# A change to a kernel

A Trainium2 kernel in raw Bass. Each change is traced through the code before it is run; then its result is given, and at the end why.

## The inputs

From the reference program:

~~~python
D_MODEL = 1024
BATCH = 1
SEQ = 256
DEPTH = 2
DEC_BATCH = 8
DEC_SEQ = 8
PAST_LEN = 256
PAGE_SIZE = 128
MIX_W = D_MODEL // 2
HG_DK = 128
HG_HEADS = MIX_W // HG_DK
HG_DV = MIX_W // HG_HEADS
HG_CHUNK = 64
NSA_HD = 64
NSA_HEADS = MIX_W // NSA_HD
NSA_KV_HEADS = 2
NSA_GROUP = NSA_HEADS // NSA_KV_HEADS
KV_W = NSA_KV_HEADS * NSA_HD
CMP_BLOCK = 32
CMP_STRIDE = 16
SLC_BLOCK = 64
TOP_N = 16
WINDOW = 512
WIN_QBLOCK = 128
SLC_QBLOCK = 64
ROPE_THETA = 500000.0
ROPE_DIM = NSA_HD // 4
D_FF = ((8 * D_MODEL // 3) + 127) // 128 * 128
CONV_W = 3
N_BRANCH = 2
NORM_EPS = 1e-6
NEG_INF = -1e30
LB_FLOOR = 1e-30
FORCE_SCORE = 1e9
IN_SIZES = (MIX_W, MIX_W, MIX_W, MIX_W, MIX_W, KV_W, KV_W, KV_W, KV_W, KV_W, KV_W, 3 * NSA_HEADS, N_BRANCH * D_MODEL)
kernel_name = 'hgrn2_nsa_convffn_hybrid_step'
~~~

The reference program's inputs, by name, type and shape:

~~~text
x_prompt: float32 [1, 256, 1024]
x_sample: float32 [8, 8, 1024]
cache_cmp_kv: float32 [2, 20, 128, 2, 2, 64]
cache_slc_kv: float32 [2, 20, 128, 2, 2, 64]
cache_win_kv: float32 [2, 8, 256, 2, 2, 64]
state_hgrn: float32 [2, 8, 4, 128, 128]
state_conv: float32 [2, 8, 2, 2816]
page_table: int32 [8, 2]
norm_mix: float32 [2, 1024]
w_in: float32 [2, 1024, 5400]
hg_lower: float32 [2, 512]
hg_norm: float32 [2, 128]
cmp_pe: float32 [2, 2, 32, 64]
cmp_w1: float32 [2, 2, 32, 64, 64]
cmp_w2: float32 [2, 2, 64, 64]
w_branch: float32 [2, 2, 512, 1024]
w_out: float32 [2, 1024, 1024]
norm_ffn: float32 [2, 1024]
w_gate_up: float32 [2, 1024, 5632]
conv_w: float32 [2, 3, 2816]
conv_b: float32 [2, 2816]
w_down: float32 [2, 2816, 1024]
norm_final: float32 [1024]
~~~

## The kernel

This version passes the check below. Parts that the changes do not touch are left out, as marked.

~~~python
from contextlib import ExitStack
import concourse.bass as bass
from concourse import mybir
F32 = mybir.dt.float32
F32R = mybir.dt.float32r
I32 = mybir.dt.int32
ALU = mybir.AluOpType
ACT = mybir.ActivationFunctionType
AX = mybir.AxisListType
P = 128
D, DEPTH, SEQ, NSEQ, STEPS, PAST = 1024, 2, 256, 8, 8, 256
PAGE, NPAGE, POOLN = 128, 2, 20
MIX, HH, HD = 512, 4, 128
# ... lines 14 to 16 left out
T = SEQ + SMP
# ... lines 18 to 20 left out
NCB = 15
NCS = NSEQ + 1
# ... lines 23 to 40 left out
DMAS.update(par=7, cmp=2 * NSEQ, w_nq=KVH * KD, w_kvc=2, w_cmp=4, kv0=4 * NPAGE + 4, kv1=4 * NPAGE + 4, st0=2, st1=2, br0=3,
            br1=3)
# ... lines 43 to 75 left out
def mm_plan():
    out = [("par", "V")] + [(f"hf{h}", "V") for h in range(HH)] + [(f"hq{h}", "V") for h in range(HH)]
    out += [(f"nq{m}", "V") for m in range(4)] + [(f"{x}{i}", "A") for x in ("hi", "kvn", "kvc") for i in range(3)]
# ... lines 79 to 81 left out
    out += [(f"wo{m}", "V") for m in range(KD)]
    for j in range(NJ):
        out += [(f"g{j}", "V"), (f"u{j}", "V")]
    return out + [(f"dn0_{m}", "V") for m in range(4)]
def ax_plan():
# ... lines 87 to 95 stand in the diff
    def scored(n):
        return [(f"sc{n}_{e}", "V") for e in range(4)]
    out += scored(0) + scored(1) + turned(0) + scored(2) + [("ov0", "V")] + turned(1) + [("ov1", "V")] + turned(2)
    out += scored(3) + [("ov2", "V")]
    for hb in range(2):
# ... lines 101 to 123 left out
class Banks:
    def __init__(self, plan, banks, full, emptied, before=None):
        self.no = {name: n for n, (name, _) in enumerate(plan)}
        self.plan, self.banks, self.full, self.emptied, self.before = plan, banks, full, emptied, before
# ... lines 128 to 130 left out
    def filled(self, name):
        return self.full, self.no[name] + 1
    def emptied_at(self, name):
        n = self.no[name]
        who = self.plan[n][1]
        return self.emptied[who], sum(1 for _, e in self.plan[:n + 1] if e == who)
    def vacant(self, name):
        n = self.no[name] - len(self.banks)
        if n >= 0:
            return self.emptied_at(self.plan[n][0])
        if self.before is None:
            return None
        if n + len(self.before.plan) >= 0:
            return self.before.emptied_at(self.before.plan[n][0])
        return self.before.before.emptied_at(self.before.before.plan[n + len(self.before.plan)][0])
class Steps:
    def __init__(self, eng):
        self.eng, self.count, self.last = eng, {}, None
    def up(self, sem):
        self.count[sem.name] = self.count.get(sem.name, 0) + 1
        self.last = (sem, self.count[sem.name])
        return sem, 1
    def settled(self):
# ... lines 154 to 166 stand in the diff
                cv_s):
    ctx = ExitStack()
    with ctx:
        def sb(name, cols, dt=F32):
            return ctx.enter_context(nc.sbuf_tensor(name, [P, cols], dt))
        def sem(name):
            return ctx.enter_context(nc.semaphore(name))
# ... lines 174 to 180 left out
        mixb = sb("mixb", 14592)
# ... lines 182 to 186 left out
        qT = work[:, 1280:2560].rearrange("p (m t) -> p m t", m=4)
        qS = work[:, 2560:2816].rearrange("p (b r s) -> p b r s", b=NSEQ, r=GRP)
        ktn = work[:, 2816:3456].rearrange("p (w t) -> p w t", w=2)
        vc = work[:, 3456:4608].rearrange("p (s g d) -> p s g d", s=NCS, g=2)
# ... lines 191 to 215 left out
        def con(name, rows=P):
            a, b = CONST[name]
            return cst_all[0:rows, a:b]
        ident, ones = con("ident"), con("ones")
        def part(buf, at, cols):
            return buf[:, at:at + cols]
        def heads(at):
            return part(mixb, at, HH * T).rearrange("p (h t) -> p h t", h=HH)
        qH, kH, pH, rH, qL, kL = (heads(1280 * n) for n in range(6))
        sgq, oH = kL, qH
# ... lines 226 to 231 stand in the diff
        krP = part(mixb, 0, HH * 2 * P).rearrange("p (h i d) -> p h i d", h=HH, i=2)
        krS = part(mixb, 14080, HH * P).rearrange("p (h d) -> p h d", h=HH)
        pcA = part(mixb, 6400, 4 * 4 * NCB).rearrange("p (g i r n) -> p g i r n", g=2, i=2, r=GRP)
        pcR = part(mixb, 6400, 4 * 4 * NCB).rearrange("p (x n) -> p x n", n=NCB)
        cmx, csm = part(mixb, 6640, 16), part(mixb, 6656, 16)
        craw = part(mixb, 9984, NCS * 512).rearrange("p (s c) -> p s c", s=NCS)
        sP = part(mixb, 11520, 4 * 512).rearrange("p (c h v) -> p c h v", c=4, h=HH)
        vX = [part(mixb, 13568, 512).rearrange("p (u c) -> p u c", u=2),
              part(mixb, 2304, 5120).rearrange("p (u c) -> p u c", u=2)[:, :, 0:256]]
        sq = part(mixb, 0, KD * T).rearrange("p (k t) -> p k t", k=KD)
# ... lines 242 to 262 left out
        kraw = part(attb, 512, NCS * NCB).rearrange("p (s n) -> p s n", s=NCS)
        kt1, kt2 = (part(attb, 1024 + 256 * n, NCS * NCB).rearrange("p (s n) -> p s n", s=NCS) for n in range(2))
# ... lines 265 to 299 left out
        landed = [sem(f"ring_landed{s}") for s in range(NSLOT)]
        pro_full, pro_x, lb_in, lb_exp = sem("pro_full"), sem("pro_x"), sem("lower_in"), sem("lower_exp")
        xin_in, y_stored = sem("x_in"), sem("y_stored")
        end_full, end_act, end_dve = sem("end_full"), sem("end_emptied_by_act"), sem("end_emptied_by_dve")
        end_h, end_sq, end_ax, end_rs_act = sem("end_h"), sem("end_squares"), sem("end_ax"), sem("end_rs_act")
        end_ax_act, end_ax_dve = sem("end_ax_emptied_by_act"), sem("end_ax_emptied_by_dve")
        end_rs_ready, eps_ready = sem("end_rs_ready"), sem("eps_ready")
        spare, half_read, zeros_ready = sem("spare"), sem("first_half_read"), sem("zeros_ready")
        first_consts_in, consts_in, copied = sem("first_consts_in"), sem("consts_in"), sem("window_copied")
        def lsem(name):
            return [sem(f"{name}_{l}") for l in range(DEPTH)]
        state_stored = [lsem("state_stored0"), lsem("state_stored1")]
        down_read, kv_stored, m_hi = lsem("down_unit_read"), lsem("keys_and_values_stored"), lsem("merged_high")
        m_lo, w_high, w_low = lsem("merged_low_ready"), lsem("weights_high"), lsem("weights_low")
        h_hi, h_lo, stored = lsem("h_high"), lsem("h_low_ready"), lsem("outputs_stored")
        mm_full, mm_act, mm_dve = lsem("mm_full"), lsem("mm_emptied_by_act"), lsem("mm_emptied_by_dve")
        ax_full, ax_act, ax_dve = lsem("ax_full"), lsem("ax_emptied_by_act"), lsem("ax_emptied_by_dve")
        squares, rs_ready, h_ready = lsem("squares"), lsem("rs_ready"), lsem("h_ready")
# ... lines 318 to 324 stand in the diff
        s_ready, sn_ready, sqo_ready = lsem("state_ready"), lsem("new_state"), lsem("o_squares")
        decayed, merged_ready, pre_ready = lsem("state_decayed"), lsem("merged_ready"), lsem("prefix_ready")
        conv_ready, gelu_ready, act_ready = lsem("conv_ready"), lsem("gelu_ready"), lsem("act_ready")
        biased, gated_up, act_hi = lsem("conv_centre"), lsem("act_product"), lsem("act_high")
        cvo_ready = lsem("cvo_ready")
        on_hi, oh_hi, on_ready = sem("on_high"), sem("oh_high"), sem("on_parts_ready")
        dve_step, act_step, pool_step = sem("dve_step"), sem("act_step"), sem("pool_step")
        squares_added, prm_ready = sem("first_squares_added"), sem("params_ready")
        qs_ready, kraw_ready, kc_ready = sem("q_sample_ready"), sem("kcmp_raw_ready"), sem("kcmp_ready")
        cmax_ready, cexp_ready, cscaled = sem("compressed_max"), sem("compressed_exp"), sem("compressed_scaled")
        oh_ready, sums_ready, rso_ready = sem("oh_parts_ready"), sem("o_square_sums"), sem("o_rs")
        oh_raw, glast_ready = sem("oh_raw"), sem("glast_ready")
        PRO = Banks(PRO_PLAN, axb, pro_full, {"V": pro_x})
        MM, AXR = [], []
        for l in range(DEPTH):
            MM.append(Banks(MM_PLAN, mmb, mm_full[l], {"A": mm_act[l], "V": mm_dve[l]}, MM[-1] if l else None))
            AXR.append(Banks(AX_PLAN, axb, ax_full[l], {"A": ax_act[l], "V": ax_dve[l]}, AXR[-1] if l else PRO))
# ... lines 342 to 371 left out
        def _(sp):
# ... lines 373 to 461 left out
            def stores_before(b, lay):
# ... lines 463 to 468 left out
                if b == "w_cmp":
                    sp.wait_ge(*MM[L].emptied_at("kvc2"))
# ... lines 471 to 496 left out
            sp.dma_start(cst_all[:, 0:NFIRST], consts[:, 0:NFIRST]).then_inc(first_consts_in, 16)
# ... lines 498 to 501 left out
            sp.dma_start(pages[0:1, :], page_table.rearrange("b n -> (b n)").unsqueeze(0)).then_inc(consts_in, 16)
# ... lines 503 to 506 left out
            sp.dma_start(cst_all[:, NFIRST:], consts[:, NFIRST:]).then_inc(consts_in, 16)
# ... lines 508 to 539 left out
        def _(pe):
            L = 0
            def begin(R, name):
                w = R.vacant(name)
                if w:
                    pe.wait_ge(*w)
                return R.bank(name)
            def mm(out, lhsT, rhs, start, stop):
                return nc.tensor.matmul(out, lhsT, rhs, start=start, stop=stop)
# ... lines 549 to 708 left out
            def sample_outputs(l):
                for y in range(2):
# ... lines 711 to 724 left out
                    last.then_inc(ax_full[L], 1)
            def state_deltas(h):
                pe.wait_ge(vx_ready[L], h + 1)
                for y in range(2):
                    bank = begin(AXR[L], f"ds{'ab'[y]}{h}")
                    rows = slice(32 * y, 32 * y + 32)
                    mm(bank[:, :], krS[rows, h, :], vX[h % 2][rows], True,
                       True).then_inc(ax_full[L], 1)
            def outputs_turned():
                pe.wait_ge(*AXR[L].emptied_at("os1"))
                for h in range(HH):
# ... lines 736 to 738 left out
                    last.then_inc(ax_full[L], 1)
# ... lines 740 to 750 left out
            def level(kk):
                m = LEVELS[kk]
                pe.wait_ge(ql_ready[L], kk + 1)
                pe.wait_ge(kl_ready[L], kk + 1)
# ... lines 755 to 763 left out
                last.then_inc(ax_full[L], 1)
                if m < STEPS:
# ... lines 766 to 768 left out
                    last.then_inc(ax_full[L], 1)
            def compressed_scores():
                banks = [begin(AXR[L], f"scc{g}") for g in range(KVH)]
                for i in range(2):
                    for r in range(GRP):
                        for g in range(KVH):
# ... lines 775 to 777 left out
                            if i and r == GRP - 1:
                                last.then_inc(ax_full[L], 1)
            def scores(n):
                i, rp = UNITS[n]
                nk = P * (i + 1)
                for rr in range(2):
                    banks = [begin(AXR[L], f"sc{n}_{2 * rr + g}") for g in range(KVH)]
                    for w in range(2):
                        for g in range(KVH):
# ... lines 787 to 789 left out
                            if w:
                                last.then_inc(ax_full[L], 1)
            def turned(n):
# ... lines 793 to 795 left out
                for x in range(2 * (i + 1)):
# ... lines 797 to 800 left out
                    last.then_inc(ax_full[L], 1)
# ... lines 802 to 805 left out
                last.then_inc(ax_full[L], 1)
            def values(n):
                i, rp = UNITS[n]
                bank = begin(AXR[L], f"ov{n}")
                pe.wait_ge(*AXR[L].emptied_at(f"tpc{n}"))
                pe.wait_ge(*AXR[L].emptied_at(f"tp{n}_{2 * i + 1}"))
# ... lines 812 to 821 left out
                last.then_inc(ax_full[L], 1)
            def sample_scores(n, hb, g):
# ... lines 824 to 829 left out
                last.then_inc(ax_full[L], 1)
# ... lines 831 to 837 left out
                last.then_inc(ax_full[L], 1)
            def sample_turned(n):
# ... lines 840 to 844 left out
                last.then_inc(ax_full[L], 1)
# ... lines 846 to 848 left out
                tr(bank[0:NCB, 2 * P:3 * P], pcb[n % 2][:, 0:NCB]).then_inc(ax_full[L], 1)
            def sample_values(n, hb, g):
                sprobT = sprobTs[n % 2]
                bank = begin(AXR[L], f"ov{n}")
                pe.wait_ge(*AXR[L].emptied_at(f"tps{n}"))
                pe.wait_ge(*AXR[L].emptied_at(f"tpn{n}"))
# ... lines 855 to 866 left out
                last.then_inc(ax_full[L], 1)
            def sample_rows_turned(hb):
                bank = begin(AXR[L], f"ovt{hb}")
                pe.wait_ge(*AXR[L].emptied_at(f"ov{5 + 2 * hb}"))
                tr(bank[:, 0:P], orow[:, :]).then_inc(ax_full[L], 1)
            def layer(l):
# ... lines 873 to 898 left out
                token_rows("kvn", KVU, 0)
                level(5)
                token_rows("kvn", KVU, 1)
                level(6)
                for q in range(4, NSEQ):
# ... lines 904 to 913 stand in the diff
                        pe.wait_ge(k_roped[L], 3)
                    for i in range(3):
                        last = tr(bank[:, P * i:P * i + TM[i]], stok[0:TM[i], i, 256 * x:256 * x + P])
                    last.then_inc(ax_full[L], 1)
                rows_turned(NSEQ)
# ... lines 919 to 923 left out
                pe.wait_ge(*AXR[L].emptied_at(f"cc{NSEQ - 1}"))
                pe.wait_ge(*AXR[L].emptied_at("cp"))
# ... lines 926 to 929 left out
                for j in range(16):
                    for v in range(2):
                        rows = cmpT[:, j % 8, 2 * v:2 * v + 2, :, j // 8:j // 8 + NCB].rearrange(
                            "p g s n -> p (g s) n")
                        last = mm(banks[v][64 * v:64 * v + 64, 0:2 * NCS * NCB], w1[:, v, j, :], rows, j == 0, j == 15)
                        if j == 15:
                            last.then_inc(ax_full[L], 1)
                for hb in range(2):
                    bank = begin(AXR[L], f"gsel{hb}")
                    if hb == 0:
                        pe.wait_ge(*MM[L].emptied_at("kvc2"))
                    mm(bank[:, 0:24], con("sel", SMP)[:, P * hb:P * hb + P], gts[0:SMP, 2, :], True,
                       True).then_inc(ax_full[L], 1)
                out_gate(0, l)
                bank = begin(AXR[L], "kcm")
                pe.wait_ge(hid_ready[L], 2)
                w2 = slot("w_cmp")
                for g in range(KVH):
                    last = mm(bank[64 * g:64 * g + 64, 0:NCS * NCB], w2[0:64, 2048:2048 + ND],
                              hid[0:64, g].rearrange("p s n -> p (s n)"), True, True)
                last.then_inc(ax_full[L], 1)
                for n in range(3):
                    bank = begin(AXR[L], f"vc{n}")
                    for y in range(6):
                        q, g = (6 * n + y) // 2, (6 * n + y) % 2
# ... lines 955 to 971 stand in the diff
                compressed_scores()
                scores(0)
                out_gate(1, l)
                scores(1)
                out_gate(2, l)
# ... lines 977 to 988 left out
                for hb in range(2):
                    pe.wait_ge(*landed_at(f"kv{hb}", l))
                    kv = slot(f"kv{hb}").rearrange("p (w s a c) -> p w s a c", w=2, s=4, a=2)
                    for x in range(4):
# ... lines 993 to 996 left out
                        last.then_inc(ax_full[L], 1)
# ... lines 998 to 1002 left out
                    for c in (2 * hb, 2 * hb + 1):
                        bank = begin(AXR[L], f"ds{c}")
                        if c == 0:
                            pe.wait_ge(*AXR[L].emptied_at("krt3"))
                            pe.wait_ge(*AXR[L].emptied_at("krt2"))
# ... lines 1008 to 1011 left out
                        last.then_inc(ax_full[L], 1)
                    if hb == 0:
                        values(3)
                    pe.wait_ge(*AXR[L].emptied_at(f"skt{hb}_3"))
                    pe.wait_ge(*AXR[L].emptied_at(f"skt{hb}_2"))
# ... lines 1017 to 1064 left out
                for u in down_units:
# ... lines 1066 to 1068 left out
                    if u == DNU + 2:
                        pe.wait_ge(glast_ready, L + 1)
                        for c in range(6):
# ... lines 1072 to 1074 left out
                            last.then_inc(ax_full[L], 1)
# ... lines 1076 to 1120 left out
        def _(sc):
# ... lines 1122 to 1130 left out
            def square_of_x(l, k, sem):
# ... lines 1132 to 1134 left out
                A(sq[:, k, :], xT[:, k, :], ACT.Square).then_inc(sem, 1)
# ... lines 1136 to 1148 left out
            def layer(l):
# ... lines 1150 to 1152 left out
                def take(R, name):
                    sc.wait_ge(*R.filled(name))
                    return R.bank(name)
# ... lines 1156 to 1159 left out
                for h in range(HH):
                    sc.wait_ge(*MM[L].emptied_at(f"hf{h}"))
                    A(kH[:, h, :], pH[:, h, :], ACT.Sigmoid, scale=-1.0)
                    A(pH[:, h, :], pH[:, h, :], ACT.Sigmoid).then_inc(*st.up(sig_ready[L]))
# ... lines 1164 to 1412 left out
            for n in range(0, 6, 2):
                R = end_ring(n)
                sc.wait_ge(*R.filled(f"y{n}"))
                half, i = n // 3, n % 3
# ... lines 1417 to 1419 left out
        def _(ve):
# ... lines 1421 to 1442 left out
            for k in range(KD):
                ve.wait_ge(*PRO.filled(f"x{k}"))
                V.tensor_copy(xT[:, k, :], PRO.bank(f"x{k}")[:, 0:T]).then_inc(pro_x, 1)
            ve.wait_ge(*PRO.filled("low"))
# ... lines 1447 to 1452 left out
            def link(ins):
                ins.then_inc(*st.up(dve_step))
                ve.wait_ge(*st.settled())
# ... lines 1456 to 1471 left out
            def layer(l):
                nonlocal L
                L = l
                def link(ins):
                    ins.then_inc(*st.up(dve_step))
                    ve.wait_ge(*st.settled())
                def take(R, name):
                    ve.wait_ge(*R.filled(name))
                    return R.bank(name)
# ... lines 1481 to 1486 left out
                V.tensor_copy(cstT[:, :, :].rearrange("p j c -> p (j c)"), bank[:, 0:16 * NJ]).then_inc(*st.up(ax_dve[L]))
                def level_q(kk):
# ... lines 1489 to 1491 left out
                    if kk >= 2:
                        ve.wait_ge(*AXR[L].filled(f"lvs{kk - 1}" if LEVELS[kk - 1] < STEPS else f"lv{kk - 1}"))
# ... lines 1494 to 1498 left out
                    ve.wait_ge(r_done[L], kk)
# ... lines 1500 to 1511 left out
                def level_take(kk):
# ... lines 1513 to 1515 left out
                    V.copy_predicated(acc[:, 0:2].rearrange("p i h t -> p (i h) t"),
                                      mask.unsqueeze(1).to_broadcast([P, 8, S1]),
                                      bank[:, :].rearrange("p (x t) -> p x t", t=S1)).then_inc(*st.up(ax_dve[L]))
# ... lines 1519 to 1527 left out
                def out_gate(h):
                    ve.wait_ge(sig_ready[L], 2 * HH + h + 1)
# ... lines 1530 to 1533 left out
                def compressed_reduce():
                    neg = con("cneg").rearrange("p (i n) -> p i n", i=2).unsqueeze(2).to_broadcast([P, 2, GRP, NCB])
                    for g in range(KVH):
                        bank = take(AXR[L], f"scc{g}")
                        V.tensor_tensor(pcA[:, g], bank[:, 0:8 * NCB].rearrange("p (i r n) -> p i r n", i=2, r=GRP), neg,
                                        ALU.add).then_inc(*st.up(ax_dve[L]))
                    ve.wait_ge(*st.settled())
                    link(V.tensor_reduce(cmx, pcR, AX.X, ALU.max))
                    V.tensor_tensor(pcR, pcR, cmx.unsqueeze(2).to_broadcast([P, 16, NCB]), ALU.subtract).then_inc(
                        *st.up(cmax_ready))
                def compressed_scale():
# ... lines 1545 to 1553 left out
                    V.tensor_tensor(pcR, pcR, csm.unsqueeze(2).to_broadcast([P, 16, NCB]), ALU.mult).then_inc(
                        *st.up(cscaled))
                def unit_reduce(n):
# ... lines 1557 to 1561 left out
                    for e in range(4):
# ... lines 1563 to 1567 left out
                        last.then_inc(*st.up(ax_dve[L]))
# ... lines 1569 to 1581 left out
                def unit_turned(n):
                    i, rp = UNITS[n]
                    for x in range(1, 2 * (i + 1), 2):
                        bank = take(AXR[L], f"tp{n}_{x}")
                        V.tensor_copy(probT[:, x, :], bank[:, :]).then_inc(*st.up(ax_dve[L]))
                def unit_out(n):
                    i, rp = UNITS[n]
                    bank = take(AXR[L], f"ov{n}")
                    V.tensor_copy(oN[:, 2 * rp:2 * rp + 2, P * i:P * i + P],
                                  bank[:, 0:256].rearrange("p (r q) -> p r q", r=2)).then_inc(*st.up(ax_dve[L]))
                def gates_by_row():
                    for hb in range(2):
                        bank = take(AXR[L], f"gsel{hb}")
                        t3 = gtmp[:, 0:24].rearrange("p (x r) -> p x r", r=GRP)
                        V.tensor_tensor(t3, bank[:, 0:24].rearrange("p (x r) -> p x r", r=GRP),
                                        con("rrow").unsqueeze(1).to_broadcast([P, 6, GRP]), ALU.mult).then_inc(
                                            *st.up(ax_dve[L]))
                        ve.wait_ge(*st.settled())
                        link(V.tensor_reduce(gsel[:, hb, :], t3, AX.X, ALU.add))
                link(V.memset(acc[:, :, :, :], 0.0))
# ... lines 1602 to 1605 left out
                def forget(h):
                    ve.wait_ge(sig_ready[L], h + 1)
                    V.tensor_scalar(pH[:, h, :], pH[:, h, :], lbl[:, 4 + h:5 + h], lbl[:, h:h + 1], ALU.mult, ALU.add)
# ... lines 1609 to 1611 left out
                    bank = take(MM[L], f"hq{h}")
                    V.tensor_tensor(qH[:, h, :], bank[:, 0:T], rs[:, 0:T], ALU.mult).then_inc(*st.up(mm_dve[L]))
                def query(h):
                    ve.wait_ge(sig_ready[L], HH + h + 1)
                    V.scalar_tensor_tensor(qH[:, h, :], qH[:, h, :], HD ** -0.5, sgq[:, h, :], ALU.mult,
                                           ALU.mult).then_inc(*st.up(mul_ready[L]))
# ... lines 1618 to 1623 stand in the diff
                        forget(h - 1)
                    if h % 2:
                        split(2 + h // 2, l)
                for h in range(HH):
                    query_in(h)
                    if h == 1:
                        bank = take(AXR[L], "rst")
                        V.tensor_copy(rsc[:, 4:6], bank[:, 0:2])
                        V.tensor_copy(rsc[0:SMP, 6:7], bank[0:SMP, 2:3]).then_inc(*st.up(ax_dve[L]))
# ... lines 1633 to 1642 left out
                for kk in range(len(LEVELS)):
                    if kk > 1:
                        level_q(kk)
                    if kk < 2:
                        raw_query(kk)
                    if kk == 2:
                        raw_query(2)
                        split(HIU, l)
# ... lines 1651 to 1656 stand in the diff
                            V.scalar_tensor_tensor(hT[:, k, :], xT[:, k, :], prm[:, k:k + 1], rs[:, 0:T], ALU.mult,
                                                   ALU.mult).then_inc(*st.up(h_ready[L]))
                            if k == 1:
                                level_take(kk)
                    else:
# ... lines 1662 to 1680 stand in the diff
                    bank = take(AXR[L], f"krt{h}")
                    V.tensor_copy(krP[:, h].rearrange("p i d -> p (i d)"), bank[:, 0:256])
                    V.tensor_copy(krS[0:SMP, h, :], bank[0:SMP, 256:384]).then_inc(*st.up(ax_dve[L]))
                compressed_reduce()
                unit_reduce(0)
# ... lines 1686 to 1703 left out
                def sample_rows_out(hb):
                    bank = take(AXR[L], f"ovt{hb}")
                    t0 = SEQ + 4 * STEPS * hb
                    V.tensor_copy(oN[:, :, t0:t0 + 4 * STEPS].rearrange("p r (b s) -> p b r s", b=4),
                                  bank[:, 0:P].rearrange("p (b r s) -> p b r s", b=4, r=GRP)).then_inc(*st.up(ax_dve[L]))
                for hb in range(2):
                    for x in (1, 3) if hb else ():
                        bank = take(AXR[L], f"skt{hb}_{x}")
                        V.tensor_copy(kvT[:, x // 2, 2 * (x % 2):2 * (x % 2) + 2, :].rearrange("p b t -> p (b t)"),
                                      bank[:, :]).then_inc(*st.up(ax_dve[L]))
# ... lines 1714 to 1717 left out
                    for c in (2 * hb, 2 * hb + 1):
# ... lines 1719 to 1728 left out
                        ve.sem_inc(*st.up(ax_dve[L]))
# ... lines 1730 to 1760 left out
                    def sample_row(n, g):
                        bank = take(AXR[L], f"ov{n}")
                        V.tensor_copy(orow[:, ND * g:ND * g + ND], bank[:, 0:ND]).then_inc(*st.up(ax_dve[L]))
# ... lines 1764 to 1774 left out
                def low(out, in_, high, sem):
                    V.tensor_tensor(out, in_, high.bitcast(F32), ALU.subtract).then_inc(*st.up(sem))
# ... lines 1777 to 1781 left out
                def output_rows(x, name):
                    bank = take(AXR[L], name)
                    rms = smb[1][:, 4 * x:4 * x + 4]
                    V.tensor_tensor(oX[x], bank[:, :].rearrange("p (h v) -> p h v", h=HH),
                                    rms.unsqueeze(2).to_broadcast([P, HH, HD]), ALU.mult).then_inc(*st.up(ax_dve[L]))
                def new_states(h):
                    ve.wait_ge(decayed[L], h + 1)
                    s0 = slot(f"st{h // 2}")[:, 0:2048].rearrange("p (h b v) -> p h b v", h=2, b=NSEQ)[:, h % 2]
                    for y in range(2):
                        bank = take(AXR[L], f"ds{'ab'[y]}{h}")
                        V.tensor_tensor(s0[:, 4 * y:4 * y + 4, :], bank[:, :].rearrange("p (b v) -> p b v", b=4),
                                        s0[:, 4 * y:4 * y + 4, :], ALU.add).then_inc(*st.up(ax_dve[L]))
                    ve.wait_ge(*st.settled())
                    ve.sem_inc(*st.up(sn_ready[L]))
                def outputs_gated(h):
# ... lines 1797 to 1799 left out
                    V.scalar_tensor_tensor(oH[:, h, SEQ:T].rearrange("p (b s) -> p b s", s=STEPS),
                                           bank[:, SEQ:512].rearrange("p (b q) -> p b q", q=32)[:, :, 0:STEPS], gain,
                                           gH[:, h, SEQ:T].rearrange("p (b s) -> p b s", s=STEPS), ALU.mult,
                                           ALU.mult).then_inc(*st.up(ax_dve[L]))
                ve.wait_ge(h_hi[L], 1)
                ve.wait_ge(*MM[L].filled("mgb3"))
# ... lines 1806 to 1827 left out
                def gated(y, n):
                    for m in range(4 * n, 4 * n + 4):
                        ve.wait_ge(*MM[L].emptied_at(f"mgb{m}"))
                        bank = take(AXR[L], f"br{'ab'[y]}{m}")
                        buf = mgs[:, m % MGB, :] if y else merged[:, m, :]
                        V.tensor_tensor(buf, bank[:, 0:T], buf, ALU.mult).then_inc(*st.up(ax_dve[L]))
# ... lines 1834 to 1853 left out
                for m in range(KD):
                    bank = take(MM[L], f"wo{m}")
                    V.tensor_tensor(xT[:, m, :], xT[:, m, :], bank[:, 0:T], ALU.add).then_inc(*st.up(x_ready[L]))
# ... lines 1857 to 1899 left out
                for u in range(DNU + 2, len(SPLIT)):
                    if u == DNU + 3:
                        for n in range(6):
# ... lines 1903 to 1906 left out
                            ve.sem_inc(*st.up(ax_dve[L]))
                    split(u, l)
                    if u == DNU + 10:
                        for m in range(4):
                            bank = take(MM[L], f"dn0_{m}")
                            V.tensor_tensor(xT[:, m, :], xT[:, m, :], bank[:, 0:T], ALU.add).then_inc(*st.up(x_ready[L]))
# ... lines 1913 to 1918 left out
                for k in range(KD + 1):
                    if 4 <= k < KD:
                        bank = take(AXR[L], f"dn1_{k - 4}")
                        V.tensor_tensor(xT[:, k, :], xT[:, k, :], bank[:, 0:T], ALU.add).then_inc(*st.up(x_ready[L]))
# ... lines 1923 to 1928 left out
                    if 4 <= k < KD:
                        ve.wait_ge(*x_tile(nxt, k))
                        ve.sem_inc(*st.up(ax_dve[L]))
# ... lines 1932 to 1938 left out
            for n in range(1, 6, 2):
                R = end_ring(n)
                ve.wait_ge(*R.filled(f"y{n}"))
                half, i = n // 3, n % 3
# ... lines 1943 to 1945 left out
        def _(po):
# ... lines 1947 to 1949 left out
            def layer(l):
                nonlocal L
                L = l
                def link(ins):
                    ins.then_inc(*st.up(pool_step))
                    po.wait_ge(*st.settled())
                def squares_up_to_added(ready):
                    for m in range(1, NADD):
                        po.wait_ge(ready, m + 1)
# ... lines 1959 to 1963 left out
                if l == 0:
                    po.wait_ge(consts_in, 32)
                po.wait_ge(*AXR[L].filled("norm1"))
                link(G.memset(rH[:, :, :], 1.0))
                po.wait_ge(mul_ready[L], 2 * HH)
                po.sem_inc(*st.up(kl_ready[L]))
                for kk in range(1, len(LEVELS)):
                    m = LEVELS[kk]
                    if m == 1:
                        po.sem_inc(*st.up(kl_ready[L]))
                    else:
                        if m > 2:
                            po.wait_ge(*AXR[L].filled(f"lvs{kk - 1}" if LEVELS[kk - 1] < STEPS else f"lv{kk - 1}"))
# ... lines 1977 to 1979 left out
                    po.wait_ge(*st.settled())
                    if kk > 1:
                        po.wait_ge(p_done[L], kk - 1)
# ... lines 1983 to 1987 left out
                    else:
# ... lines 1989 to 1993 left out
                        link(last)
                    po.sem_inc(*st.up(r_done[L]))
                for i in range(3):
                    n = TM[i]
                    po.wait_ge(*MM[L].emptied_at(f"kvn{i}"))
                    for w in range(2):
                        x = stok[0:n, i, 256 * w:256 * w + P].rearrange("p (g d) -> p g d", g=2)[:, :, 0:16]
                        tc, ts = (rtmp[0:n, 64 * y:64 * y + 32].rearrange("p (g d) -> p g d", g=2) for y in range(2))
                        a, b = CONST["cosk"]
                        link(G.tensor_tensor(tc, x, cst_all[0:n, a + 16 * i:a + 16 * i + 16].unsqueeze(1).to_broadcast(
                            [n, 2, 16]), ALU.mult))
                        a, b = CONST["sink"]
                        link(G.tensor_tensor(ts, x, cst_all[0:n, a + 16 * i:a + 16 * i + 16].unsqueeze(1).to_broadcast(
                            [n, 2, 16]), ALU.mult))
                        link(G.tensor_tensor(x[:, :, 0:8], tc[:, :, 0:8], ts[:, :, 8:16], ALU.subtract))
                        link(G.tensor_tensor(x[:, :, 8:16], ts[:, :, 0:8], tc[:, :, 8:16], ALU.add))
                    po.sem_inc(*st.up(k_roped[L]))
                po.wait_ge(*AXR[L].filled(f"lv{len(LEVELS) - 1}"))
                G.tensor_tensor(kL[:, :, :], kH[:, :, :], rH[:, :, :], ALU.mult).then_inc(*st.up(kl_ready[L]))
# ... lines 2013 to 2019 stand in the diff
                po.wait_ge(*MM[L].emptied_at("hi2"))
                def values_by_sequence(h):
                    if h >= 2:
                        po.wait_ge(*AXR[L].filled(f"dsb{h - 2}"))
                    v = vH[0:SMP, 2, P * h:P * h + P].unsqueeze(1).unsqueeze(1).to_broadcast([SMP, 2, 2, P])
                    own = con("seqrow", SMP).rearrange("p (u b) -> p u b", u=2).unsqueeze(3).to_broadcast([SMP, 2, 2, P])
                    G.tensor_tensor(vX[h % 2][0:SMP].rearrange("p u (b v) -> p u b v", b=2), v, own,
                                    ALU.mult).then_inc(*st.up(vx_ready[L]))
                def decay(h):
# ... lines 2029 to 2034 stand in the diff
                decay(0)
                decay(1)
                values_by_sequence(2)
                decay(2)
                values_by_sequence(3)
                decay(3)
                for m in range(KD):
                    po.wait_ge(*AXR[L].emptied_at(f"bra{m}"))
                    G.tensor_tensor(merged[:, m, :], merged[:, m, :], mgs[:, m % MGB, :], ALU.add).then_inc(
                        *st.up(merged_ready[L]))
                squares_up_to_added(squares_x[L])
                po.wait_ge(*MM[L].filled("wo7"))
                for n in range(2):
                    G.memset(gext[n][:, 0:2], 0.0)
                for j in range(NJ + 1):
                    gx = gext[j % 2]
                    if j < NJ:
                        if j >= 2:
                            po.wait_ge(conv_ready[L], j - 1)
                        G.tensor_copy(gx[:, 2 + SEQ:GX].rearrange("p (b s) -> p b s", b=NSEQ)[:, :, 0:2],
                                      cstT[:, j, :].rearrange("p (b w) -> p b w", b=NSEQ)).then_inc(*st.up(pre_ready[L]))
                    if j:
                        gp = gext[(j - 1) % 2]
                        po.wait_ge(*MM[L].emptied_at(f"g{j - 1}"))
                        G.tensor_copy(glast[:, j - 1, 0:2], gp[:, SEQ:SEQ + 2])
                        link(G.tensor_copy(glast[:, j - 1, 2:18].rearrange("p (b w) -> p b w", b=NSEQ),
                                           gp[:, 2 + SEQ:GX].rearrange("p (b s) -> p b s", b=NSEQ)[:, :,
                                                                                                STEPS:STEPS + 2]))
                po.sem_inc(glast_ready, 1)
            for l in range(DEPTH):
                layer(l)
def shape_constants(np):
    out = np.zeros((P, NCONST), np.float32)
    def put(name, v):
        a, b = CONST[name]
        v = np.asarray(v, np.float32)
        out[:v.shape[0], a:b] = v.reshape(v.shape[0], -1)
# ... lines 2072 to 2083 stand in the diff
    pos = np.concatenate([np.arange(SEQ), PAST + np.tile(np.arange(STEPS), NSEQ)])
    def table(pos):
# ... lines 2086 to 2092 stand in the diff
        put(cn, c)
        put(sn, s)
    ang = angles(np.concatenate([pos, np.zeros(64)])).reshape(3, P, half).transpose(1, 0, 2)
    put("cosk", np.concatenate([np.cos(ang), np.cos(ang)], 2))
    put("sink", np.concatenate([np.sin(ang), np.sin(ang)], 2))
    q = np.arange(P)
    put("causal", np.concatenate([np.zeros((P, P)), np.where(q[None, :] <= q[:, None], 0, NEG)], 1))
    end = np.arange(NCB) * 16 + 31
    ok = np.stack([end[None, :] <= (q[:, None] + P * i) for i in range(2)], 1)
    put("cneg", np.where(ok, 0, NEG))
    put("c01", ok)
    b4, s = q // 32, q % 8
    key = np.arange(SMP)
    put("newneg", np.stack([np.where((key[None, :] // 8 == 4 * hb + b4[:, None]) & (key[None, :] % 8 <= s[:, None]), 0,
                                     NEG) for hb in range(2)], 1))
    ks, qs = np.arange(P)[:, None] % CHUNK, np.arange(CHUNK)[None, :]
# ... lines 2109 to 2145 left out
~~~

## The check

Each version is built for the chip and then run in the instruction-level simulator with its race detector on. The run must end, and the outputs must be finite and agree with the reference within bounds. A version can fail by a data race, a semaphore race, a deadlock, NaN or inf, wrong values, a read of memory that it has not written, or a refusal by the build. The simulator fills memory that was never written with NaN and refuses most reads of bytes that still belong to an earlier tile. The race detector takes semaphore waits and drains, with what follows from them, as order. Queue order serves between TensorE's matmuls and transposes, except in the row-tile case below; on another engine it does not order a compute instruction's write after an earlier compute instruction's read, whatever the distance. It also counts as data races, when nothing orders them, two engines on one PSUM bank and 32-partition quadrant, reads included; two matmuls from different row tiles of one tiling mode into one bank and quadrant; and two Pool instructions in which different Q7 cores both read or both write the same 16 partitions, the cores being counted from each operand's start partition. A wait on an engine's compute instruction covers its earlier compute instructions. Most reads of SBUF or PSUM bytes last written under another tensor's name are refused, padding included.

## Change 1, to the kernel above

~~~diff
--- before.py
+++ after.py
@@ -87,9 +87,9 @@
     out = [("cst", "V"), ("norm1", "A"), ("rst", "V")]
     out += level_plan(0) + level_plan(1) + level_plan(2) + [(f"cc{s}", "A") for s in range(4)]
     out += level_plan(3) + level_plan(4) + level_plan(5) + level_plan(6) + [(f"cc{s}", "A") for s in range(4, NSEQ)]
-    out += [(f"nqr{m}", "V") for m in range(4)] + [("kt0", "A"), ("kt1", "V")]
+    out += [("kt0", "A"), ("kt1", "V")]
     out += [("cp", "A"), ("hidk", "A"), ("hidv", "A"), ("gsel0", "V"), ("gsel1", "V")]
-    out += [("kcm", "A")] + [(f"vc{n}", "A") for n in range(3)] + [("kcr", "V")]
+    out += [("kcm", "A")] + [(f"vc{n}", "A") for n in range(3)]
     out += [(f"krt{h}", "AV"[h % 2]) for h in range(HH)] + [("scc0", "V"), ("scc1", "V")]
     def turned(n):
         return [(f"tp{n}_{x}", "AV"[x % 2]) for x in range(2 * (UNITS[n][0] + 1))] + [(f"tpc{n}", "A")]
@@ -154,13 +154,14 @@
         return self.last
 CONST = {}
 _at = 0
-for _name, _w in (("ident", P), ("ones", P), ("perm", P), ("cosq", T), ("sinq", T), ("cosk", 48), ("sink", 48),
+for _name, _w in (("ident", P), ("ones", P), ("cosq", T), ("sinq", T), ("cosk", 48), ("sink", 48),
                   ("ccmp", NCB), ("scmp", NCB), ("causal", 2 * P), ("cneg", 2 * NCB), ("c01", 2 * NCB),
                   ("newneg", 2 * SMP), ("level", 7 * CHUNK), ("sel", 2 * P), ("seqrow", 4), ("rrow", GRP)):
     CONST[_name] = (_at, _at + _w)
     _at += _w
 NCONST = _at
-NFIRST = CONST["perm"][1]
+NFIRST = CONST["ones"][1]
+TURN = [8, 9, 10, 11, 12, 13, 14, 15, 0, 1, 2, 3, 4, 5, 6, 7] + list(range(16, 32))
 def hybrid_step(nc, x_prompt, x_sample, cache_cmp, cache_slc, cache_win, state_hgrn, state_conv, page_table, norm_mix,
                 w_in, hg_lower, hg_norm, cmp_pe, cmp_w1, cmp_w2, w_branch, w_out, norm_ffn, w_gate_up, conv_w, conv_b,
                 w_down, norm_final, consts, y_p, y_s, cmp_p, cmp_s, slc_p, slc_s, win_p, win_s, hg_p, hg_s, cv_p,
@@ -226,6 +227,7 @@
         qL_flat = part(mixb, 5120, 1280 + 32)
         oX = [part(mixb, at, 512).rearrange("p (h v) -> p h v", h=HH) for at in (1280, 1792, 3840, 4352)]
         qraw = part(work, 0, HH * T).rearrange("p (h t) -> p h t", h=HH)
+        qturn = part(mixb, 9984, HH * T).rearrange("p (h t) -> p h t", h=HH)
         vH = part(mixb, 7680, 3 * MIX).rearrange("p (i c) -> p i c", i=3)
         acc = part(mixb, 9216, 3 * 256).rearrange("p (i h t) -> p i h t", i=3, h=HH)
         gH = heads(9984)
@@ -318,7 +320,7 @@
         entry_hi, entry_lo = lsem("entry_high"), lsem("entry_low")
         x_ready, squares_x = lsem("x_ready"), lsem("squares_of_new_x")
         k_roped, rows_ready = lsem("k_roped"), lsem("compressor_rows_ready")
-        q_ready, hid_ready, sig_ready = lsem("q_ready"), lsem("hidden_ready"), lsem("sigmoid_ready")
+        q_ready, hid_ready, sig_ready = sem("q_ready"), lsem("hidden_ready"), lsem("sigmoid_ready")
         mul_ready, ql_ready, kl_ready = lsem("hgrn_inputs_ready"), lsem("q_level_ready"), lsem("k_level_ready")
         r_done, p_done, max_ready = lsem("r_updated"), lsem("p_updated"), lsem("max_ready")
         exp_ready, scaled, vx_ready = lsem("exp_ready"), lsem("probs_scaled"), lsem("vx_ready")
@@ -904,10 +906,6 @@
                     rows_turned(q)
                 compressed_rows(0, l)
                 compressed_rows(1, l)
-                for m in range(4):
-                    bank = begin(AXR[L], f"nqr{m}")
-                    pe.wait_ge(*MM[L].emptied_at(f"nq{m}"))
-                    mm(bank[:, 0:T], con("perm"), qraw[:, m, :], True, True).then_inc(ax_full[L], 1)
                 for x in range(2):
                     bank = begin(AXR[L], f"kt{x}")
                     if x == 0:
@@ -955,17 +953,13 @@
                         last = mm(bank[0:NCB, ND * y:ND * y + ND], hid[64:128, g, q, :], w2[64:128, 2048:2048 + ND], True,
                                   True)
                     last.then_inc(ax_full[L], 1)
-                bank = begin(AXR[L], "kcr")
-                pe.wait_ge(kraw_ready, L + 1)
-                mm(bank[:, 0:NCS * NCB], con("perm"), kraw.rearrange("p s n -> p (s n)"), True, True).then_inc(
-                    ax_full[L], 1)
                 pe.wait_ge(kl_ready[L], len(LEVELS) + 1)
                 for h in range(HH):
                     bank = begin(AXR[L], f"krt{h}")
                     for i in range(3):
                         last = tr(bank[0:TM[i], P * i:P * i + P], kL[:, h, P * i:P * i + TM[i]])
                     last.then_inc(ax_full[L], 1)
-                pe.wait_ge(q_ready[L], 4)
+                pe.wait_ge(q_ready, L + 1)
                 pe.wait_ge(*AXR[L].emptied_at("kt1"))
                 pe.wait_ge(*AXR[L].emptied_at("vc2"))
                 pe.wait_ge(kc_ready, L + 1)
@@ -1618,6 +1612,14 @@
                 def raw_query(m):
                     bank = take(MM[L], f"nq{m}")
                     V.tensor_tensor(qraw[:, m, :], bank[:, 0:T], rs[:, 0:T], ALU.mult).then_inc(*st.up(mm_dve[L]))
+                def rotate(step):
+                    if step == 0:
+                        ve.wait_ge(*AXR[L].filled("cc2"))
+                        link(V.stream_shuffle(qturn.rearrange("p h t -> p (h t)"), qraw.rearrange("p h t -> p (h t)"),
+                                              TURN))
+                    else:
+                        x, table = (qturn, "sinq") if step == 1 else (qraw, "cosq")
+                        link(V.tensor_tensor(x, x, con(table).unsqueeze(1).to_broadcast([P, HH, T]), ALU.mult))
                 for h in range(HH):
                     forget_in(h)
                     if h:
@@ -1651,6 +1653,7 @@
                         raw_query(3)
                     if 3 <= kk < 6:
                         split(HIU + kk - 2, l)
+                        rotate(kk - 3)
                     if kk == 6:
                         ve.wait_ge(*MM[L].filled("kvn2"))
                         for k in range(KD):
@@ -1662,19 +1665,13 @@
                         level_take(kk)
                 link(V.tensor_tensor(qL[:, :, :], qH[:, :, :], pH[:, :, :], ALU.mult))
                 ve.sem_inc(*st.up(ql_ready[L]))
-                for m in range(4):
-                    bank = take(AXR[L], f"nqr{m}")
-                    V.tensor_tensor(qT[:, m, :], bank[:, 0:T], con("sinq"), ALU.mult).then_inc(*st.up(ax_dve[L]))
+                V.tensor_tensor(qT[:, :, :], qturn, qraw, ALU.add).then_inc(*st.up(q_ready))
                 bank = take(AXR[L], "kt1")
                 V.tensor_copy(ktn[:, 1, :], bank[:, 0:T]).then_inc(*st.up(ax_dve[L]))
-                for m in range(4):
-                    link(V.tensor_tensor(qraw[:, m, :], qraw[:, m, :], con("cosq"), ALU.mult))
-                    V.tensor_tensor(qT[:, m, :], qT[:, m, :], qraw[:, m, :], ALU.add).then_inc(*st.up(q_ready[L]))
                 gates_by_row()
-                bank = take(AXR[L], "kcr")
-                rot = bank[:, 0:NCS * NCB].rearrange("p (s n) -> p s n", s=NCS)
-                V.tensor_tensor(kt1, rot, con("scmp").unsqueeze(1).to_broadcast([P, NCS, NCB]), ALU.mult).then_inc(
-                    *st.up(ax_dve[L]))
+                ve.wait_ge(kraw_ready, L + 1)
+                link(V.stream_shuffle(kt1.rearrange("p s n -> p (s n)"), kraw.rearrange("p s n -> p (s n)"), TURN))
+                V.tensor_tensor(kt1, kt1, con("scmp").unsqueeze(1).to_broadcast([P, NCS, NCB]), ALU.mult)
                 link(V.tensor_tensor(kt2, kraw, con("ccmp").unsqueeze(1).to_broadcast([P, NCS, NCB]), ALU.mult))
                 V.tensor_tensor(kcT[:, :, :], kt1, kt2, ALU.add).then_inc(*st.up(kc_ready))
                 for h in (1, 3):
@@ -2013,7 +2010,7 @@
                 po.wait_ge(*st.settled())
                 po.sem_inc(*st.up(r_done[L]))
                 po.sem_inc(*st.up(r_done[L]))
-                po.wait_ge(q_ready[L], 4)
+                po.wait_ge(q_ready, L + 1)
                 for b in range(NSEQ):
                     last = G.tensor_copy(qS[:, b], qT[:, :, SEQ + STEPS * b:SEQ + STEPS * (b + 1)])
                 last.then_inc(*st.up(qs_ready))
@@ -2029,6 +2026,7 @@
                     s0 = slot(f"st{h // 2}")[:, 0:2048].rearrange("p (h b v) -> p h b v", h=2, b=NSEQ)[:, h % 2]
                     end = pH[:, h, SEQ:T].rearrange("p (b s) -> p b s", s=STEPS)[:, :, STEPS - 1:STEPS]
                     G.tensor_tensor(s0, s0, end.to_broadcast([P, NSEQ, HD]), ALU.mult).then_inc(*st.up(decayed[L]))
+                po.wait_ge(*AXR[L].filled(f"cc{NSEQ - 1}"))
                 values_by_sequence(0)
                 values_by_sequence(1)
                 po.wait_ge(*AXR[L].filled("os1"))
@@ -2072,12 +2070,6 @@
     put("ident", np.eye(P))
     put("ones", np.ones((P, P)))
     half = ND // 8
-    perm = np.zeros((P, P))
-    for g in range(2):
-        for d in range(half):
-            perm[64 * g + half + d, 64 * g + d] = -1
-            perm[64 * g + d, 64 * g + half + d] = 1
-    put("perm", perm)
     inv = np.float32(500000.0) ** (-np.arange(half, dtype=np.float32) * np.float32(2.0) / np.float32(2 * half))
     def angles(pos):
         return pos.astype(np.float32)[:, None] * inv[None, :].astype(np.float32)
@@ -2086,7 +2078,7 @@
         ang = angles(pos)
         c, s = np.ones((ND, len(pos)), np.float32), np.zeros((ND, len(pos)), np.float32)
         c[:half] = c[half:2 * half] = np.cos(ang).T
-        s[:half] = s[half:2 * half] = np.sin(ang).T
+        s[:half], s[half:2 * half] = -np.sin(ang).T, np.sin(ang).T
         return np.tile(c, (2, 1)), np.tile(s, (2, 1))
     for (cn, sn), ps in ((("cosq", "sinq"), pos), (("ccmp", "scmp"), np.arange(NCB) * 16 + 31)):
         c, s = table(ps)
~~~

### Trace

1. The hunks, in order.
- `ax_plan`: `nqr0..3` and `kcr`, all emptied by "V", leave the plan, so later entries change number.
- `CONST` loses `perm`, `NFIRST` ends at `ones`, and `TURN` is added.
- `qturn` is new: `mixb` columns 9984 to 11264 (HH·T = 4·320).
- `q_ready` becomes one semaphore for both layers.
- PE: the `nqr` matmuls and their waits on `emptied_at(nq{m})` go. The `kcr` matmul and its wait on `kraw_ready` go. The `q_ready` wait is now `L + 1`.
- DVE: `rotate(step)` is added and called at kk = 3, 4, 5. One add writes `qT`. `kt1` comes from a shuffle of `kraw`.
- Pool: it waits on `q_ready` at `L + 1`, and on `filled("cc7")` before `values_by_sequence(0)`.
- Host: `perm` goes, and the first half of the sine table is negated.

2. Do plan and increments still agree? PE loses 4 + 1 increments of `ax_full`, and the plan loses 5 names. DVE loses 4 + 1 increments of `ax_dve`, and 5 "V" names go. `filled`, `emptied_at` and `vacant` are all computed from the plan, so the counts move together. `vacant` still guards each bank after the shift.

3. `q_ready`. DVE increments it once per layer, giving 1 at l = 0 and 2 at l = 1. PE and Pool wait for `L + 1`. The second increment comes after DVE has taken banks of layer 1. PE fills those after its layer-0 wait. Pool's layer-0 wait precedes its `vx_ready` and `merged_ready` increments, which layer 0 needs in order to finish. Each wait is therefore met by one increment only.

4. Who else owns columns 9984 to 11264? `craw` spans 9984 + 9·512 = 14592 in nine slots, and `gH = heads(9984)` spans 9984 to 11264. `qturn` covers `craw` slot 0 (9984–10496), slot 1 (10496–11008) and half of slot 2 (11008–11264). All three are views of the one tensor `mixb`, so no name rule applies between them.

5. Does the shuffle overwrite `craw` while PE reads it? `rotate(0)` has `ve.wait_ge(*AXR[L].filled("cc2"))`. The plan places `cc0..3` after level 2, and PE fills `cc{q}` in `rows_turned(q)`. A wait on the fill of `cc2` covers the PE instructions for q = 0, 1, 2. The body of `rows_turned` and the writes into `craw` are left out. On the printed indices, three slots match three names. `rows_turned(3)` onward would read from column 11520, outside `qturn`.

6. Can that wait deadlock? DVE reaches kk = 3 after `level_take(2)`. The vacancy of `cc0..2` needs earlier level banks, which DVE has already emptied, or `cc` banks emptied by ACT. Nothing there needs a DVE instruction after `rotate(0)`.

7. The DVE chain on `qraw` and `qturn`. `raw_query(3)` writes `qraw[:, 3]` at kk = 2 with an increment on `mm_dve`, not a link. The Trainium skill, "VectorE: DVE Perf Modes", warns that a same-engine read after write needs a semaphore. After that write come `level_take(2)`, then `level_q(3)` and `split(HIU + 1)`, then the shuffle. `level_q(3)` waits on `filled("lvs2")` or `filled("lv2")`. That does not carry DVE's write, because PE's level 2 waited on `ql_ready`, `kl_ready` and emptied banks, all from before it. `rotate(0)` also waits on `filled("cc2")`, and PE issued that after level 2. Whether `level_q`, `split` or `level_take` hold a link is in lines left out. Any link there covers earlier DVE work. Steps 0, 1 and 2 are each linked. The shuffle's read of `qraw` therefore settles before the in-place `cosq` multiply at kk = 5. The `link` on `qL` precedes the final add.

8. The write to `qT` and the later writer of `gH`. In the old code the `qT` write followed `filled("nqr0")`. It now follows `level_take(6)` and the wait on `filled("kvn2")`. An earlier user of `work[:, 1280:2560]` is not among the printed lines. The add reads `qturn` and increments `q_ready`. Does `gH` get written before that add ends? PE calls `out_gate(0, l)` before `pe.wait_ge(q_ready, L + 1)`, but after `begin("gsel1")`. The DVE `out_gate(h)` waits on `sig_ready` at `2*HH + h + 1`. It runs after the links in `gates_by_row`, which cover the add. If ACT writes `gH` directly, order can come through PE. `gsel0` is plan entry kt1 + 4 and `gsel1` is kt1 + 5. `vacant` reaches `emptied_at("kt1")` at `gsel1` or earlier for five banks or fewer. DVE's `kt1` copy is issued after the add, so that wait covers it. The bank count and the writer of `gH` are left out.

9. Waits lost with the removed blocks. PE's waits on `nq{m}` protected only its read of `qraw`, which is gone. PE's wait on `kraw_ready` moved to DVE as `ve.wait_ge(kraw_ready, L + 1)`, ahead of both reads of `kraw`. PE still waits on `kc_ready`. Pool formerly learned through `q_ready` that `nqr3`, and so `cc7`, was filled. The new `filled("cc7")` wait restores this for `vX[0]` (13568–14080, `craw` slot 7). `krS` (14080–14592, slot 8) is written after a `take` of `krt{h}`, which PE fills after `rows_turned(NSEQ)`. `qS` lies in `work` and follows `q_ready` as before.

10. The key path on DVE. The shuffle into `kt1` is linked, so the in-place `scmp` multiply reads settled data. That multiply has no increment, but the link on the `kt2` multiply waits on a later DVE instruction and covers it. The add into `kcT` is then ordered. `kt1` (`attb` 1024–1159) is written after `kraw_ready`, which implies `kcm` was filled. The old write came after `kcr`, three banks later. Any other user of those columns is left out.

11. Values. The old product was out[d] = −x[8+d] and out[8+d] = x[d], at partitions 0 and 64, times sin. `TURN` swaps 0–7 with 8–15 and is its own inverse, so direction does not matter. The new table gives −sin for rows 0–7 and +sin for rows 8–15, which matches the old product. In a 32-way permute per quadrant, partitions 32–47 and 96–111 are swapped as well. There `s` is 0 and the data are finite, so the product is 0. `cosq` multiplies the unshuffled `qraw`. Both tables come from `table`, so keys match too.

12. Legality and written bytes. The shuffle goes SBUF to SBUF in fp32 on 128 partitions from partition 0, and the same skill page lists it as a 32-way permute. It reads all four heads of `qraw`, which is 1280 columns, all written. It reads all 135 columns of `kraw`, as the old matmul did. Two-input operations start in quadrant 0. `sinq` and `cosq` were already in the second constants DMA and are now read at kk = 4 and 5. The DVE wait on `consts_in` is not printed. Pool waits for 32 at l = 0, and `level_q` waits on Pool's `r_done`, which carries that order.

13. Weighing. No fault follows from the printed lines, and counts, values and semaphores close. The riskiest new access is the shuffle's write to `qturn` over `craw` slots 0–2, closed by `ve.wait_ge(*AXR[L].filled("cc2"))`. The main open points are possible races: the `gH` write against the add, and the `qraw[:, 3]` read. Both rest on omitted lines. The forecast is a pass, with a data race as the likeliest alternative.

Verdict before the run: it passes the check (chance of passing: 66 in 100).

### Result

The version passed the check. It also gave the right result on a Trainium2 chip.

## Why change 1 passed

A near version failed with a data race:

~~~text
RaceCondition: Single-core race (core 0)
WRITE(mixb) without proper synchronization with prior op READ(mixb) which is PE instruction #650, but this WRITE is only synchronized with PE instructions through #637.
Prior Instruction I-2104 :  PE Matmult wait:S[compressor_rows_ready_0]>=8 out=[dt.float32@ax2_set:[[512, 128], [1, 128]]] in=[dt.float32@consts_set:[[2178, 128], [1, 128]], dt.float32@mixb_set+13568:[[14592, 128], [1, 128]]] start_tensor_calc=True stop_tensor_calc=True is_transpose=True tile_size=(128, 128) tile_position=(0, 0) 
[cut]
~~~

From that version to this one:

~~~diff
--- before.py
+++ after.py
@@ -2027,4 +2027,5 @@
                     end = pH[:, h, SEQ:T].rearrange("p (b s) -> p b s", s=STEPS)[:, :, STEPS - 1:STEPS]
                     G.tensor_tensor(s0, s0, end.to_broadcast([P, NSEQ, HD]), ALU.mult).then_inc(*st.up(decayed[L]))
+                po.wait_ge(*AXR[L].filled(f"cc{NSEQ - 1}"))
                 values_by_sequence(0)
                 values_by_sequence(1)
~~~

The weakest place was Pool's write of `vX[0]`, `mixb` columns 13568–14080, which is slot 7 of `craw` (9984 + 7·512 = 13568). The near version's message shows a PE transpose waiting on `compressor_rows_ready_0` >= 8 and reading `mixb_set+13568`. That matches `rows_turned(7)`, whose body is left out. The write is cut from the message; it is likely `values_by_sequence(0)`, since the only differing line stands just before it.

The rule comes from the check and the message: a write after another engine's read needs a semaphore wait that covers the read. In the kernel before the change, Pool's `po.wait_ge(q_ready[L], 4)` followed DVE's `take` of `nqr3`, which PE filled after `rows_turned(7)`. With the `nqr` matmuls gone, `q_ready` no longer carries that order: the write was synchronized with PE only through #637, while the read is #650.

The added `po.wait_ge(*AXR[L].filled(f"cc{NSEQ - 1}"))` waits on the PE increment for `cc7` and so covers that read. The Trainium skill, "Trainium Architecture — The Big Picture", says engines synchronize only through semaphores, so without the wait Pool could overwrite rows still being read; that version on a chip is not run.

The same kind of wait, `filled("cc2")`, guards the shuffle into `qturn` over slots 0–2; a version without it is not run.

The trace in hindsight. No step's conclusion is shown false, but step 10 miscounts: in the old plan `kcr` stood four entries after `kcm`, not three.

Step 9 decided it: it traced Pool's lost order through `q_ready` and `nqr3` and placed `vX[0]` on `craw` slot 7, the offset 13568 in the message. Step 13 ranked the `qturn` write as riskiest, though the near run broke at the `cc7` wait.

Steps 5, 7, 8 and 10 rested on left-out lines: `rows_turned`, links in `level_q` or `split`, the writer of `gH` and the bank count, and other users of `kt1`'s columns. Step 12's order is printed: `level_q` waits on `r_done` before `rotate` reads the tables. The pass settles the doubts on `gH` and `qraw[:, 3]` for the race detector; the chip run confirms the values of step 11.

To carry over. When matmuls are removed from a chain that ends in a semaphore, list every engine waiting on that semaphore and check which earlier PE reads the wait used to cover. Any later write to aliased columns of the same buffer that no other wait covers then needs its own wait on the last of those reads.
